# A change to a kernel

A Trainium2 kernel in Tile. Each change is traced through the code before it is run; then its result is given, and at the end why.

## The inputs

From the reference program:

~~~python
D_MODEL = 1024
BATCH = 1
SEQ = 512
DEPTH = 2
GRID_W = 64
NA_HEADS = 8
NA_HEAD_DIM = 64
NA_WIDTH = NA_HEADS * NA_HEAD_DIM
NA_WIN_R = 8
NA_WIN_C = 16
DA_HEADS = 4
DA_HEAD_DIM = 64
DA_V_DIM = 2 * DA_HEAD_DIM
DA_WIDTH = DA_HEADS * DA_V_DIM
MIX_WIDTH = NA_WIDTH + DA_WIDTH
IN_COLS = 4 * NA_WIDTH + 4 * DA_WIDTH
Q_BLOCK = 128
T5_BUCKETS = 32
T5_MAX_EXACT = 8
T5_MAX_DIST = 128
NORM_EPS = 1e-6
SUBLN_EPS = 1e-5
kernel_name = "hybrid_natten_diffattn_encoder"
_drawn_inputs = setup_inputs
def setup_inputs(seed: int = 0) -> dict:
    key = jax.random.key(seed)
    ks = jax.random.split(key, 12)
    f32 = jnp.float32
    x = jax.random.normal(ks[0], (BATCH, SEQ, D_MODEL), f32)
    norm_g = 1.0 + 0.01 * jax.random.normal(ks[1], (DEPTH, D_MODEL), f32)
    w_in = jax.random.normal(ks[2], (DEPTH, D_MODEL, IN_COLS), f32) * D_MODEL ** -0.5
    na_rpb = 0.1 * jax.random.normal(ks[3], (DEPTH, NA_HEADS, 2 * NA_WIN_R - 1, 2 * NA_WIN_C - 1), f32)
    lambda_q1 = 0.1 * jax.random.normal(ks[4], (DEPTH, DA_HEAD_DIM), f32)
    lambda_k1 = 0.1 * jax.random.normal(ks[5], (DEPTH, DA_HEAD_DIM), f32)
    lambda_q2 = 0.1 * jax.random.normal(ks[6], (DEPTH, DA_HEAD_DIM), f32)
    lambda_k2 = 0.1 * jax.random.normal(ks[7], (DEPTH, DA_HEAD_DIM), f32)
    subln_g = 1.0 + 0.01 * jax.random.normal(ks[8], (DEPTH, DA_V_DIM), f32)
    t5_table = 0.1 * jax.random.normal(ks[9], (T5_BUCKETS, DA_HEADS), f32)
    w_out = jax.random.normal(ks[10], (DEPTH, MIX_WIDTH, D_MODEL), f32) * MIX_WIDTH ** -0.5
    final_g = 1.0 + 0.01 * jax.random.normal(ks[11], (D_MODEL,), f32)
    return {"x": x, "norm_g": norm_g, "w_in": w_in, "na_rpb": na_rpb,
            "lambda_q1": lambda_q1, "lambda_k1": lambda_k1,
            "lambda_q2": lambda_q2, "lambda_k2": lambda_k2,
            "subln_g": subln_g, "t5_table": t5_table,
            "w_out": w_out, "final_g": final_g}
def setup_inputs(seed=0):
    import zlib
    import numpy as np
    out = dict(_drawn_inputs(seed))
    spreads = {}
    factors = {'norm_g': 5.848, 'na_rpb': 7.171, 'lambda_q1': 2.965, 'subln_g': 8.0, 'final_g': 5.654}
    for name, (base, spread) in spreads.items():
        noise = np.random.default_rng([zlib.crc32(name.encode()), seed]).standard_normal(out[name].shape)
        drawn = base * np.exp(spread * noise) if base else spread * noise
        out[name] = __import__('jax').numpy.asarray(drawn.astype(out[name].dtype))
    for name, factor in factors.items():
        out[name] = (out[name] * factor).astype(out[name].dtype)
    return out
~~~

## The kernel

This version passes the check below.

~~~python
import math
from contextlib import ExitStack
import concourse.bass as bass
import concourse.tile as tile
from concourse import mybir
from concourse.masks import make_identity
from concourse._compat import with_exitstack
F32 = mybir.dt.float32
F32R = mybir.dt.float32r
AF = mybir.ActivationFunctionType
ALU = mybir.AluOpType
PSUM = bass.MemoryType.PSUM
DRAM = bass.MemoryType.DRAM
P = 128
S = 512
D = 1024
DEPTH = 2
KC = D // P
ROWS = 8
GW = 64
NB = 4
C8 = 8
HW = S + 64
NEG_BIG = 1e30
W4_BUFS = 6
WARM = (7, 2)
WRAW_BUFS = 2
QK_BUFS = 4
ORDER = ("VB0", "QB0", "QB1", "VB1", "QB2", "GB0", "QB3", "VA0", "QA0", "GB1",
         "QA1", "VA1", "QA2", "QA3", "GA0", "GA1")
FILL_B = 5400
FILL_A = 7200
A_TILES = ((0, 1), (1, 1), (2, 1), (0, 3))
A_PV = ((1, 128, 128, 0, 128), (3, 640, 256, 256, 128), (0, 0, 768, 0, 384), (2, 384, 128, 128, 128))
NA_BLOCKS = ((0, (0, 1, 2, 3)), (1, (0, 1, 2, 3)), (3, (2, 3, 0, 1)))
UNITS = tuple(u + str(i) for u in ("VB", "VA", "QB", "QA", "GB", "GA") for i in range(4 if u[0] == "Q" else 2))
T5_EDGES = (1, 2, 3, 4, 5, 6, 7, 8, 12, 16, 23, 32, 46, 64, 91, 512)
def _view(t, off, dims):
    return bass.AP(tensor=t.tensor, offset=t.offset + off, ap=[list(t.ap[0])] + [list(d) for d in dims])
@with_exitstack
def hybrid_encoder(ctx: ExitStack, tc: tile.TileContext, x, norm_g, w_in, na_rpb,
                   lambda_q1, lambda_k1, lambda_q2, lambda_k2,
                   subln_g, t5_table, w_out, final_g, out):
    nc = tc.nc
    const = ctx.enter_context(tc.tile_pool(name="const", bufs=1))
    big = ctx.enter_context(tc.tile_pool(name="big", bufs=2))
    wp = ctx.enter_context(tc.tile_pool(name="wp", bufs=2))
    qk = ctx.enter_context(tc.tile_pool(name="qk", bufs=2))
    w4 = ctx.enter_context(tc.tile_pool(name="w4", bufs=W4_BUFS))
    ypool = ctx.enter_context(tc.tile_pool(name="ypool", bufs=4))
    work = ctx.enter_context(tc.tile_pool(name="work", bufs=2))
    small = ctx.enter_context(tc.tile_pool(name="small", bufs=6))
    dram = ctx.enter_context(tc.tile_pool(name="dram", bufs=1, space=DRAM))
    ps_p = ctx.enter_context(tc.tile_pool(name="ps_p", bufs=3, space=PSUM))
    ps_s = ctx.enter_context(tc.tile_pool(name="ps_s", bufs=2, space=PSUM))
    ps_t = ctx.enter_context(tc.tile_pool(name="ps_t", bufs=2, space=PSUM))
    ps_v = ctx.enter_context(tc.tile_pool(name="ps_v", bufs=1, space=PSUM))
    V, A, G, T = nc.vector, nc.scalar, nc.gpsimd, nc.tensor
    g_first = w4.tile([1, D], F32, name="g_row", tag="w4k")
    A.dma_start(out=g_first, in_=norm_g[0:1, :])
    ident = const.tile([P, P], F32, name="ident")
    make_identity(nc, ident)
    nhalf = const.tile([P, NB], F32, name="nhalf")
    G.memset(nhalf, -0.5)
    ones_r = const.tile([P, 2], F32R, name="ones_r")
    A.activation(out=ones_r, in_=nhalf[:, 0:2], func=AF.Copy, scale=-2.0)
    one_row = const.tile([1, P], F32, name="one_row")
    V.memset(one_row, 1.0)
    def load_raw(src, hf):
        r = wp.tile([P, 4, 256], F32, name="wraw", bufs=WRAW_BUFS)
        nc.sync.dma_start(out=r.rearrange("p k c -> p (k c)"), in_=src[hf])
        return r
    soon = []
    class Weights:
        def __init__(self, seq):
            self.seq = seq
            self.raw = {}
            self.work = []
            self.ready = {}
            self.taken = 0
        def load(self, n, hf):
            if n < len(self.seq):
                self.raw[n, hf] = load_raw(self.seq[n][0], hf)
        def queue(self, n):
            if n >= len(self.seq):
                return
            if self.seq[n][1]:
                wh, wl = (qk.tile([P, 4, S], F32R, name="kt", bufs=2).rearrange("p k (a c) -> p (k a) c", a=2)
                          for _ in range(2))
            else:
                wh = wp.tile([P, KC, 256], F32R, name="wh")
                wl = wp.tile([P, KC, 256], F32R, name="wl")
            self.ready[n] = (wh, wl)
            def hi(i):
                r = self.raw[n, i // 2]
                A.copy(out=wh[:, 2 * i:2 * i + 2, :], in_=r[:, 2 * (i % 2):2 * (i % 2) + 2, :])
            def lo(i):
                r = self.raw[n, i // 2]
                ks = slice(2 * i, 2 * i + 2)
                V.tensor_tensor(out=wl[:, ks, :], in0=r[:, 2 * (i % 2):2 * (i % 2) + 2, :],
                                in1=wh[:, ks, :].bitcast(F32), op=ALU.subtract)
                if i % 2:
                    self.load(n + 1, i // 2)
            for i in range(5):
                self.work.append((n, [lambda i=i: lo(i - 1)] * (i > 0) + [lambda i=i: hi(i)] * (i < 4)))
        def piece(self):
            while soon:
                soon.pop(0)()
            if self.work:
                for f in self.work.pop(0)[1]:
                    f()
        def take(self, ahead=1):
            n = self.taken
            self.taken += 1
            while self.work and self.work[0][0] <= n:
                self.piece()
            for i in range(ahead):
                self.queue(max(self.ready) + 1)
            return self.ready.pop(n) if len(self.ready) > 1 else self.ready[n]
    def bias_b(h):
        y = work.tile([P, 560], F32, name="yb")
        nc.sync.dma_start(out=y, in_=t5_table[h])
        return y
    def bias_a(l, h):
        ba = work.tile([P, 12 * 64], F32, name="ba")
        nc.sync.dma_start(out=ba, in_=na_rpb[l, h])
        return ba
    def lambda_load(l):
        lv = work.tile([P, 4, 64], F32, name="lv", tag="s2", bufs=3)
        for i, t in enumerate((lambda_q1, lambda_k1, lambda_q2, lambda_k2)):
            nc.gpsimd.dma_start(out=lv[:, i, :], in_=t[l:l + 1, :].broadcast_to([P, 64]))
        sg = const.tile([P, 1], F32, name=f"sg{l}")
        nc.gpsimd.dma_start(out=sg, in_=subln_g[l:l + 1, :].rearrange("o d -> d o"))
        return lv, sg
    def lambdas(l, lv, sg):
        pr = work.tile([P, 2, 64], F32, name="pr", tag="s2", bufs=3)
        V.tensor_tensor(out=pr, in0=lv[:, 0::2, :], in1=lv[:, 1::2, :], op=ALU.mult)
        sm = small.tile([P, 2], F32, name="sm", bufs=1)
        V.tensor_reduce(out=sm, in_=pr, axis=mybir.AxisListType.X, op=ALU.add)
        A.activation(out=sm, in_=sm, func=AF.Exp)
        lam_init = 0.8 - 0.6 * math.exp(-0.3 * l)
        nlam = const.tile([P, 1], F32, name=f"nlam{l}")
        V.tensor_tensor(out=nlam, in0=sm[:, 1:2], in1=sm[:, 0:1], op=ALU.subtract)
        V.tensor_scalar_add(nlam, nlam, -lam_init)
        V.tensor_scalar_mul(sg, sg, 0.5 * (1.0 - lam_init))
        return nlam, sg
    def split(ps, oh, ol):
        A.copy(out=oh, in_=ps)
        V.tensor_tensor(out=ol, in0=ps, in1=oh.bitcast(F32), op=ALU.subtract)
    def rstd(ss):
        rs = small.tile([P, 1], F32, name="rs")
        G.tensor_tensor(out=rs, in0=ss, in1=nhalf[:, 0:1], op=ALU.pow)
        return rs
    def norm_stat(xt):
        junk = w4.tile([P, D], F32, name="w4k")
        ss = small.tile([P, 1], F32, name="ss")
        A.activation(out=junk, in_=xt, func=AF.Square, scale=1.0 / 32, accum_out=ss)
        G.tensor_scalar_add(ss, ss, 1e-6)
        return junk, rstd(ss)
    def spread(row):
        gps = [ps_s.tile([P, S], F32, name="st") for _ in range(2)]
        for i, gp in enumerate(gps):
            T.matmul(out=gp, lhsT=one_row, rhs=row[:, i * S:(i + 1) * S], start=True, stop=True)
        return gps
    def norm_scale(xt, gps, xn, rs):
        for hf in range(2):
            cs = slice(hf * S, (hf + 1) * S)
            V.scalar_tensor_tensor(out=xn[:, cs], in0=xt[:, cs], scalar=rs, in1=gps[hf],
                                   op0=ALU.mult, op1=ALU.mult)
    def norm_turn(t, xn):
        c0 = 64 + t * P
        for hf in range(2):
            pt = ps_t.tile([P, 4, P], F32, name="pt")
            for i in range(4):
                kc = 4 * hf + i
                T.transpose(out=pt[:, i, :], in_=xn[:, kc * P:(kc + 1) * P], identity=ident)
            ks = slice(4 * hf, 4 * hf + 4)
            split(pt, hTh[:, ks, c0:c0 + P], hTl[:, ks, c0:c0 + P])
        if t == NB - 1:
            for z in (hTh, hTl):
                nc.sync.dma_start(out=z[:, :, 0:64].bitcast(F32), in_=z[:, :, S:HW].bitcast(F32))
    def norm_apply(t, xt, gps, xn, rs):
        norm_scale(xt, gps, xn, rs)
        norm_turn(t, xn)
    def proj_fm(w, col, c0, done):
        wh, wl = w
        pp = ps_p.tile([P, S], F32, name="pp")
        cs = slice(col, col + P)
        n = 0
        for a, b in ((wh, hTh), (wh, hTl), (wl, hTh)):
            for kc in range(KC):
                T.matmul(out=pp, lhsT=a[:, kc, cs], rhs=b[:, kc, c0:c0 + S],
                         start=(n == 0), stop=(n == 3 * KC - 1))
                n += 1
                if n == 3 * KC:
                    done(pp)
                yield 230
    def proj_tm(w, c0, done):
        wh, wl = w
        pp = ps_p.tile([P, S], F32, name="pp")
        n = 0
        for kc in range(KC):
            for a, b in ((kh, wh), (kh, wl), (kl, wh)):
                T.matmul(out=pp[:, 0:256], lhsT=a[kc][:, c0:c0 + P], rhs=b[:, kc, :],
                         start=(n == 0), stop=(n == 3 * KC - 1))
                n += 1
                if n == 3 * KC:
                    done(pp)
                yield 118
    def evac_q(pp):
        res = []
        for m in range(2):
            q = qk.tile([P, S], F32R, name="qs", bufs=QK_BUFS)
            src = pp[64 * m:64 * m + 64, :]
            A.activation(out=q[0:64], in_=src, func=AF.Copy, scale=0.125)
            V.scalar_tensor_tensor(out=q[64:128], in0=src, scalar=0.125, in1=q[0:64].bitcast(F32),
                                   op0=ALU.mult, op1=ALU.subtract)
            res.append(q)
        return res
    def evac_k(pp, natural, direct=False):
        kt = qk.tile([P, 4, S], F32R, name="kt", bufs=2)
        for m in range(2):
            src = pp[64 * m:64 * m + 64, :]
            if natural:
                src = src.rearrange("p (b r c) -> p b r c", r=ROWS, c=C8)
            for p0 in (0, 64) if direct else (0,):
                kh, kl = kt[p0:p0 + 64, m, :], kt[p0:p0 + 64, 2 + m, :]
                if natural:
                    kh, kl = (z.rearrange("p (r b c) -> p b r c", r=ROWS, c=C8) for z in (kh, kl))
                A.copy(out=kh, in_=src)
                V.tensor_tensor(out=kl, in0=src, in1=kh.bitcast(F32), op=ALU.subtract)
        if not direct:
            soon.append(lambda: A.dma_start(out=kt[64:128].bitcast(F32), in_=kt[0:64].bitcast(F32)))
        return [(kt[:, m, :], kt[:, 2 + m, :]) for m in range(2)]
    def evac_gate(pp):
        th = work.tile([P, S], F32, name="th", bufs=2)
        A.activation(out=th, in_=pp, func=AF.Tanh, scale=0.5)
        u = work.tile([P, S], F32, name="u", bufs=2)
        V.scalar_tensor_tensor(out=u, in0=th, scalar=1.0, in1=pp, op0=ALU.add, op1=ALU.mult)
        return u
    late, later, turns = [], [], []
    def run(jobs):
        while jobs:
            jobs.pop(0)()
    def attn_b(h, q, k, vt, yb, nlam, sg, yout, fill, finished):
        pair = {}
        def weigh(qp):
            if qp == 0:
                pair["pv"] = ps_v.tile([P, S], F32, name="pv")
            pv, (ph, pl) = pair["pv"], pair[qp]
            n = 0
            for kt in range(4):
                for vs, pp in ((0, ph), (0, pl), (1, ph)):
                    T.matmul(out=pv[:, qp * 256:(qp + 1) * 256], lhsT=vt[:, kt, h % 2, vs, :], rhs=pp[:, kt, :],
                             start=(n == 0), stop=(n == 11))
                    n += 1
            if qp == 1:
                close(pv)
        def close(pv):
            sq, su = (work.tile([64, S], F32, name=nm, tag="s2", bufs=3) for nm in ("sq", "su"))
            A.activation(out=sq, in_=pv[0:64], func=AF.Square)
            A.activation(out=su, in_=pv[64:P], func=AF.Square)
            V.tensor_tensor(out=sq, in0=sq, in1=su, op=ALU.add)
            A.activation(out=yout, in_=pv, func=AF.Copy, scale=sg)
            sr = work.tile([P, S], F32R, name="sr", tag="s2", bufs=3)
            A.copy(out=sr[0:64], in_=sq)
            V.tensor_tensor(out=sr[64:P], in0=sq, in1=sr[0:64].bitcast(F32), op=ALU.subtract)
            later.append(lambda: head_norm(pv, sr))
        def head_norm(pv, sr):
            T.matmul(out=pv[0:2, :], lhsT=ones_r, rhs=sr, start=True, stop=True)
            row = work.tile([1, S], F32, name="row", tag="th", bufs=2)
            V.tensor_scalar(out=row, in0=pv[0:1, :], scalar1=1.0 / P, scalar2=1e-5, op0=ALU.mult, op1=ALU.add)
            ms = small.tile([P, 4], F32, name="ms")
            nc.gpsimd.dma_start(out=ms, in_=row.rearrange("o (p a) -> o p a", a=4))
            rs = small.tile([P, 4], F32, name="rsb")
            G.tensor_tensor(out=rs, in0=ms, in1=nhalf, op=ALU.pow)
            rs_d = dram.tile([1, S], F32, name="rs_d", bufs=2)
            nc.gpsimd.dma_start(out=rs_d.rearrange("o (p a) -> (o p) a", a=4), in_=rs)
            rb = work.tile([P, S], F32, name="rb", tag="u", bufs=2)
            nc.gpsimd.dma_start(out=rb, in_=rs_d.broadcast_to([P, S]))
            G.tensor_tensor(out=yout, in0=yout, in1=rb, op=ALU.mult)
            finished()
        for qt in range(4):
            qp, qi = divmod(qt, 2)
            if qi == 0:
                pair[qp] = [w4.tile([P, 4, 256], F32R, name=nm, tag="w4k") for nm in ("pth", "ptl")]
            e = w4.tile([P, 2, S], F32, name="w4k")
            mn = small.tile([P, 2], F32, name="mn")
            z = small.tile([P, 2], F32, name="z")
            sts = []
            for m in range(2):
                st = ps_s.tile([P, S], F32, name="st")
                sts.append(st)
                for i in range(2):
                    T.matmul(out=st, lhsT=q[m][:, qt * P:(qt + 1) * P], rhs=k[m][i], start=(i == 0), stop=(i == 1))
            for m, st in enumerate(sts):
                lt = work.tile([P, S], F32, name="lt", bufs=2)
                V.tensor_tensor_reduce(out=lt, in0=st, in1=yb[:, 48 - 16 * qt:560 - 16 * qt],
                                       scale=-1.0, scalar=3e38, op0=ALU.add, op1=ALU.min,
                                       accum_out=mn[:, m:m + 1])
                A.activation(out=e[:, m, :].rearrange("p (b r c) -> p b r c", r=ROWS, c=C8),
                             in_=lt.rearrange("p (r b c) -> p b r c", r=ROWS, c=C8),
                             func=AF.Exp, bias=mn[:, m:m + 1], scale=-1.0, accum_out=z[:, m:m + 1])
            fill(700)
            run(later)
            W.piece()
            fill(800)
            run(turns)
            rz = small.tile([P, 2], F32, name="rz")
            V.reciprocal(out=rz, in_=z)
            A.activation(out=e[:, 0, :], in_=e[:, 0, :], func=AF.Copy, scale=rz[:, 0:1])
            V.tensor_scalar_mul(rz[:, 1:2], rz[:, 1:2], nlam)
            V.scalar_tensor_tensor(out=e[:, 0, :], in0=e[:, 1, :], scalar=rz[:, 1:2], in1=e[:, 0, :],
                                   op0=ALU.mult, op1=ALU.add)
            W.piece()
            fill(1800)
            run(late)
            W.piece()
            fill(FILL_B - 3300)
            def turn(e=e, qp=qp, qi=qi):
                pt = ps_t.tile([P, 4, P], F32, name="pt")
                for kt in range(4):
                    T.transpose(out=pt[:, kt, :], in_=e[:, 0, kt * P:(kt + 1) * P], identity=ident)
                split(pt, *(z[:, :, qi * P:(qi + 1) * P] for z in pair[qp]))
                if qi == 1:
                    late.append(lambda: weigh(qp))
            turns.append(turn)
    def attn_a(hd, half, q, k, vt, ba, s_out, fill, finished):
        et = w4.tile([P, 4, 256], F32, name="ea", tag="w4k")
        ptt = []
        z = small.tile([P, 4], F32, name="za")
        mn = small.tile([P, 4], F32, name="mna")
        rz = small.tile([P, 4], F32, name="rza")
        sts, es = [], []
        for j, (k0, dk) in enumerate(A_TILES):
            if j % 2 == 0:
                sts.append(ps_s.tile([P, S], F32, name="st"))
            st = sts[-1][:, (j % 2) * 256:(j % 2) * 256 + 256]
            for i in range(2):
                T.matmul(out=st, lhsT=q[:, j * P:(j + 1) * P],
                         rhs=k[i].rearrange("p (t c) -> p t c", c=P)[:, k0:k0 + dk + 1:dk, :],
                         start=(i == 0), stop=(i == 1))
        for j in range(4):
            st = sts[j // 2][:, (j % 2) * 256:(j % 2) * 256 + 256]
            e = et[:, j, :]
            es.append(e)
            i0 = (0, 4, 4, 8)[j]
            V.tensor_tensor_reduce(out=e, in0=st, in1=ba[:, 64 * i0:64 * i0 + 256],
                                   scale=-1.0, scalar=3e38, op0=ALU.add, op1=ALU.min, accum_out=mn[:, j:j + 1])
            A.activation(out=e, in_=e, func=AF.Exp, bias=mn[:, j:j + 1], scale=-1.0, accum_out=z[:, j:j + 1])
        fill(700)
        run(later)
        W.piece()
        fill(800)
        run(turns)
        for j in range(0, 4, 2):
            V.reciprocal(out=rz[:, j:j + 2], in_=z[:, j:j + 2])
            V.tensor_scalar_mul(es[j], es[j], rz[:, j:j + 1])
            A.activation(out=es[j + 1], in_=es[j + 1], func=AF.Copy, scale=rz[:, j + 1:j + 2])
        W.piece()
        fill(2600)
        run(late)
        W.piece()
        fill((FILL_A - 4100) // 2)
        W.piece()
        fill((FILL_A - 4100) // 2)
        def turn():
            ptt.extend(w4.tile([P, 8, P], F32R, name=nm, tag="w4k") for nm in ("pth", "ptl"))
            for g in range(2):
                pt = ps_t.tile([P, 4, P], F32, name="pt")
                for i in range(4):
                    T.transpose(out=pt[:, i, :], in_=es[2 * g + i // 2][:, (i % 2) * P:(i % 2 + 1) * P], identity=ident)
                split(pt, *(z[:, 4 * g:4 * g + 4, :] for z in ptt))
            late.append(weigh)
        turns.append(turn)
        def weigh():
            pv = ps_v.tile([P, S], F32, name="pv")
            for n, (t, o, d, q0, dq) in enumerate(A_PV):
                for i, pp in enumerate(ptt):
                    T.matmul(out=_view(pv, q0, [[dq, 2], [1, P]]), lhsT=vt[:, t, hd % 4, :],
                             rhs=_view(pp, o, [[d, 2], [1, P]]),
                             start=(n == 0 and i == 0), stop=(n == 3 and i == 1))
            tmp = work.tile([P, S], F32, name="tmpa", tag="s2", bufs=3)
            lo = 64 * half
            hi = 64 - lo
            A.activation(out=tmp[lo:lo + 64], in_=pv[hi:hi + 64], func=AF.Copy, scale=0.5)
            V.scalar_tensor_tensor(out=s_out[lo:lo + 64], in0=pv[lo:lo + 64], scalar=0.5, in1=tmp[lo:lo + 64],
                                   op0=ALU.mult, op1=ALU.add)
            finished()
    seq = []
    for l in range(DEPTH):
        seq += [(w_in[l, UNITS.index(u)], False) for u in ORDER if u in UNITS]
        seq += [(w_out[l, i], i == 3) for i in range(4)]
    W = Weights(seq)
    def norm_gain(src):
        g = w4.tile([P, D], F32, name="g_bc", tag="w4k")
        nc.sync.dma_start(out=g, in_=src.broadcast_to([P, D]))
        return [g[:, 0:S], g[:, S:D]]
    xs_d = dram.tile([NB, P, D], F32, name="xs_d")
    def x_load(t):
        xi = ypool.tile([P, D], F32, name="y")
        nc.sync.dma_start(out=xi, in_=x[t])
        return xi
    def behind(i, p):
        if p is not None:
            tc.add_manual_dep(i, p, mybir.DependencyInfo(mybir.DependencyClass.NoSync,
                                                         mybir.DependencyReason.DATA), reason="order")
    def pinned(start):
        last = {}
        for i in nc.cur_bb.bb.instructions[start:]:
            behind(i, last.get(i.engine))
            last[i.engine] = i.name
        return last
    def held(start, last):
        for i in nc.cur_bb.bb.instructions[start:]:
            behind(i, last.get(i.engine))
    mark = len(nc.cur_bb.bb.instructions)
    xt = [x_load(0)]
    raws = [load_raw(W.seq[0][0], 0)]
    xt.append(x_load(1))
    raws.append(load_raw(W.seq[0][0], 1))
    xt += [x_load(t) for t in range(2, NB)]
    hTh, hTl = (const.tile([P, KC, HW], F32R, name=nm) for nm in ("hTh", "hTl"))
    def warm(n):
        wm = ps_v.tile([P, S], F32, name="pv")
        for i in range(n):
            T.matmul(out=wm[:, 0:P], lhsT=ident, rhs=ident, start=True, stop=True)
    warm(WARM[0])
    gps = spread(g_first)
    warm(WARM[1])
    kh = [hTh[:, i] for i in range(KC)]
    kl = [hTl[:, i] for i in range(KC)]
    w = [wp.tile([P, KC, 256], F32R, name=nm) for nm in ("wh", "wl")]
    lo, hi = slice(0, 4), slice(4, 8)
    def conv0(ks, r):
        A.copy(out=w[0][:, ks, :], in_=r)
        G.tensor_tensor(out=w[1][:, ks, :], in0=r, in1=w[0][:, ks, :].bitcast(F32), op=ALU.subtract)
    ns = [norm_stat(xt[0])]
    conv0(lo, raws[0])
    ns.append(norm_stat(xt[1]))
    norm_apply(0, xt[0], gps, *ns[0])
    conv0(hi, raws[1])
    ns.append(norm_stat(xt[2]))
    vb0 = big.tile([P, NB, 2, 2, P], F32R, name="v")
    def vb0_evac(t, pp):
        split(pp[:, 0:256].rearrange("p (h d) -> p h d", h=2), vb0[:, t, :, 0, :], vb0[:, t, :, 1, :])
    for hf in range(2):
        W.load(1, hf)
    W.queue(1)
    W.taken = 1
    def vb0_part(pp, t, hs, b, first):
        for k0 in (0, 4):
            for h in hs:
                for kc in range(k0, k0 + 4):
                    T.matmul(out=pp[:, 0:256], lhsT=h[kc][:, 64 + t * P:64 + t * P + P], rhs=b[:, kc, :],
                             start=(first and h is kh and kc == 0), stop=(not first and kc == KC - 1))
    for t in range(NB):
        pp = ps_p.tile([P, S], F32, name="pp")
        vb0_part(pp, t, (kh, kl), w[0], True)
        if t + 1 < NB:
            norm_apply(t + 1, xt[t + 1], gps, *ns[t + 1])
        vb0_part(pp, t, (kh,), w[1], False)
        if t == 0:
            ns.append(norm_stat(xt[3]))
        if t:
            W.piece()
            W.piece()
        vb0_evac(t, pp)
    loads = [lambda_load(l) for l in range(DEPTH)]
    lams = []
    for l in range(DEPTH):
        yp = {i: ypool.tile([P, 2, S], F32, name="y") for i in (2, 3, 0, 1)}
        ys = [yp[i // 2][:, i % 2, :] for i in range(8)]
        vs = {"VB0": vb0} if l == 0 else {}
        qks, gate, out_done = {}, {}, {}
        def finished(c, parts):
            out_done[c] = out_done.get(c, 0) + 1
            if out_done[c] == parts:
                out_done[c] = True
                gated(c)
        def gated(c):
            if out_done.get(c) is True and c in gate:
                G.tensor_tensor(out=ys[c], in0=ys[c], in1=gate.pop(c), op=ALU.mult)
        def keep_gate(c, pp):
            gate[c] = evac_gate(pp)
            gated(c)
        def unit(u):
            kind, i = u[:2], int(u[2])
            if u in vs:
                return
            w = W.take()
            if kind in ("VB", "VA"):
                nh, c0 = (2, 64) if kind == "VB" else (4, 0)
                v = big.tile([P, NB, nh, 2, 256 // nh], F32R, name="v")
                for t in range(NB):
                    yield from proj_tm(w, c0 + t * P, lambda pp, t=t: split(
                        pp[:, 0:256].rearrange("p (h d) -> p h d", h=nh), v[:, t, :, 0, :], v[:, t, :, 1, :]))
                vs[u] = v
            elif kind in ("QB", "QA"):
                qq = []
                yield from proj_fm(w, 0, 64, lambda pp: qq.extend(evac_q(pp)))
                nat = kind == "QB"
                yield from proj_fm(w, P, 64 if nat else 0, lambda pp: qks.update({u: (qq, evac_k(pp, nat, u == "QB0"))}))
            else:
                c = 2 * i + (4 if kind == "GB" else 0)
                for m in range(2):
                    yield from proj_fm(w, m * P, 64, lambda pp, m=m: keep_gate(c + m, pp))
        def units():
            for u in ORDER:
                yield from unit(u)
        flow = units()
        def fill(ns):
            while ns > 0:
                step = next(flow, None)
                if step is None:
                    return
                ns -= step
        def fill_with_weights(ns):
            while ns > 0:
                W.piece()
                fill(min(ns, 2300))
                ns -= 2300
        if l:
            fill_with_weights(48 * 118)
            turn()
            fill_with_weights(48 * 118)
        fill_with_weights(24 * 230)
        if l == 0:
            lams = [lambdas(i, *loads[i]) for i in range(DEPTH)]
        yb = bias_b(0)
        fill_with_weights(24 * 230)
        nlam, sg = lams[l]
        fill_with_weights(24 * 230)
        for h in range(4):
            b, yb = yb, (bias_b(h + 1) if h < 3 else None)
            if h == 3:
                ba = bias_a(l, 0)
            attn_b(h, *qks["QB%d" % h], vs["VB%d" % (h // 2)], b, nlam, sg, ys[4 + h], fill,
                   lambda h=h: finished(4 + h, 1))
        yTh, yTl = ([None] * 4, [None] * 4)
        def y_split(c):
            i = c // 2
            if c % 2 == 0:
                for z, nm in ((yTh, "yTh"), (yTl, "yTl")):
                    z[i] = w4.tile([P, 2, S], F32R, name=nm, tag="yT" if i > 1 else "w4k", bufs=4 if i > 1 else W4_BUFS)
            split(ys[c], yTh[i][:, c % 2, :], yTl[i][:, c % 2, :])
        for hd in range(8):
            b, ba = ba, (bias_a(l, hd + 1) if hd < 7 else None)
            p, half = divmod(hd, 2)
            q, k = qks["QA%d" % p]
            if hd >= 4:
                y_split(hd)
            attn_a(hd, half, q[half], k[half], vs["VA%d" % (p // 2)].rearrange("p t h s d -> p t h (s d)"),
                   b, ys[p], fill, lambda p=p: finished(p, 2))
        fill(1 << 30)
        run(later)
        run(turns)
        last = l == DEPTH - 1
        xt = [None] * NB
        def residual(t):
            if l == 0:
                xt[t] = x_load(t)
            else:
                xt[t] = ypool.tile([P, D], F32, name="y")
                nc.sync.dma_start(out=xt[t], in_=xs_d[t])
        residual(0)
        residual(1)
        sst = small.tile([P, NB, 2], F32, name="sst", bufs=1)
        def half_k(z):
            return z.rearrange("p (k a) c -> p k (a c)", a=2)
        def out_part(pp, t, half, ws):
            wh, wl = ws
            for kc in range(4):
                k = 4 * (1 - half) + kc
                for i, (a, b) in enumerate(((yTh, wh), (yTh, wl), (yTl, wh))):
                    T.matmul(out=pp, lhsT=a[k // 2][:, k % 2, t * P:(t + 1) * P], rhs=b[:, kc, :],
                             start=(half + kc + i == 0), stop=(half == 1 and kc == 3 and i == 2))
                W.piece() if kc % 2 else None
        def out_sum(pp, t, un):
            cs = slice(un * S, (un + 1) * S)
            V.tensor_tensor(out=xt[t][:, cs], in0=pp, in1=xt[t][:, cs], op=ALU.add)
            A.activation(out=pp, in_=xt[t][:, cs], func=AF.Square, scale=1.0 / 32,
                         accum_out=sst[:, t, un:un + 1])
            if last:
                V.tensor_tensor(out=xn[t][:, cs], in0=xt[t][:, cs], in1=gps[un], op=ALU.mult)
        pps = [ps_p.tile([P, S], F32, name="pp") for _ in range(3)]
        ws = [half_k(z) for z in W.take()]
        out_part(pps[0], 0, 0, ws)
        run(late)
        out_part(pps[1], 1, 0, ws)
        for c in (0, 1):
            y_split(c)
        out_part(pps[2], 2, 0, ws)
        for c in (2, 3):
            y_split(c)
        residual(2)
        residual(3)
        gps = norm_gain(final_g.rearrange("(o d) -> o d", o=1) if last else norm_g[l + 1:l + 2, :])
        xn = [x2[:, i, :] for x2 in [big.tile([P, 2, D], F32, name="xn", tag="v") for _ in range(2)] for i in range(2)]
        pps.append(ps_v.tile([P, S], F32, name="pv"))
        out_part(pps[3], 3, 0, ws)
        ws = [half_k(z) for z in W.take(2)]
        for t in range(NB):
            out_part(pps[t], t, 1, ws)
            out_sum(pps[t], t, 0)
        ws = [[half_k(z) for z in W.take(0)]]
        ws.append([half_k(z) for z in W.take()])
        for t in range(NB):
            pp = ps_p.tile([P, S], F32, name="pp")
            for half in range(2):
                out_part(pp, t, half, ws[half])
            out_sum(pp, t, 1)
            ss = small.tile([P, 1], F32, name="ss")
            V.tensor_scalar(out=ss, in0=sst[:, t, 0:1], scalar1=sst[:, t, 1:2], scalar2=1e-6,
                            op0=ALU.add, op1=ALU.add)
            rs = rstd(ss)
            if last:
                A.activation(out=xn[t][:, 0:384], in_=xn[t][:, 0:384], func=AF.Copy, scale=rs)
                V.tensor_scalar_mul(xn[t][:, 384:D], xn[t][:, 384:D], rs)
                for p0 in (0, 64):
                    nc.sync.dma_start(out=out[t, p0:p0 + 64], in_=xn[t][p0:p0 + 64])
            else:
                norm_scale(xt[t], gps, xn[t], rs)
                nc.sync.dma_start(out=xs_d[t], in_=xt[t])
                if t:
                    norm_turn(t - 1, xn[t - 1])
        turn = None if last else lambda z=xn[NB - 1]: norm_turn(NB - 1, z)
    pinned(mark)
_INS = ['x', 'norm_g', 'w_in', 'na_rpb', 'lambda_q1', 'lambda_k1', 'lambda_q2', 'lambda_k2',
        'subln_g', 't5_table', 'w_out', 'final_g']
_OUTS = [((4, 128, 1024), 'float32')]
def _blocked(x):
    return x.reshape(8, 8, 8, 1024).transpose(1, 0, 2, 3).reshape(4, 128, 1024)
def _raster(y):
    return y.reshape(8, 8, 8, 1024).transpose(1, 0, 2, 3).reshape(1, 512, 1024)
def _halves(w):
    k = w.shape[0] // 256
    return w.reshape(2, k, 128, w.shape[1]).transpose(0, 2, 1, 3).reshape(2, 128, 1024)
def _pack_in(w):
    import numpy as np
    base = {"VB": 3072, "VA": 1024, "GB": 3584, "GA": 1536}
    res = []
    for u in UNITS:
        i, c = int(u[2]), base.get(u[:2])
        if c is None:
            c = (2048 if u[1] == "B" else 0) + 128 * i
            res.append(_halves(np.concatenate([w[:, c:c + 128], w[:, c + 512:c + 640]], axis=1)))
        else:
            res.append(_halves(w[:, c + 256 * i:c + 256 * i + 256]))
    return np.stack(res)
def _pack_out(w):
    import numpy as np
    return np.stack([_halves(w[r:r + 512, c:c + 512]) for c in (0, 512) for r in (512, 0)])
def _na_bias(rpb):
    import numpy as np
    res = np.full((8, 3, 2, 8, 8, 4, 8, 8), -NEG_BIG, np.float32)
    for n, (jq, blocks) in enumerate(NA_BLOCKS):
        for bq in range(2):
            for cq in range(8):
                c = 16 * jq + 8 * bq + cq
                cs = min(max(c - 8, 0), 48)
                for i, b in enumerate(blocks):
                    for ck in range(8):
                        k = 16 * jq - 8 + 8 * b + ck
                        if cs <= k < cs + 16:
                            for rq in range(8):
                                for rk in range(8):
                                    res[:, n, bq, rq, cq, i, rk, ck] = rpb[:, rk - rq + 7, k - c + 15]
    return res.transpose(0, 2, 3, 4, 1, 5, 6, 7).reshape(8, 128, 768)
def _t5_bias(table):
    import numpy as np
    p = np.arange(128)
    rel = np.arange(560)[None, :] - 48 - (64 * (p // 8 % 8) + 8 * (p // 64) + p % 8)[:, None]
    bucket = sum((np.abs(rel) >= e).astype(np.int64) for e in T5_EDGES) + 16 * (rel > 0)
    return np.ascontiguousarray(table[bucket].transpose(2, 0, 1))
def _layout(name, a):
    import numpy as np
    a = np.asarray(a)
    if name == "x":
        return _blocked(a[0])
    if name == "t5_table":
        return _t5_bias(a)
    per_layer = {"w_in": _pack_in, "w_out": _pack_out, "na_rpb": _na_bias}.get(name)
    return a if per_layer is None else np.stack([per_layer(z) for z in a])
def kernel(**inputs):
    import numpy as _np
    import concourse.bacc as _bacc
    import concourse.tile as _tile
    from concourse import mybir as _mybir
    from concourse.bass_utils import run_bass_kernel_spmd as _run
    nc = _bacc.Bacc("TRN2", target_bir_lowering=False, num_devices=1)
    arrays, args = {}, []
    for name in _INS:
        a = _np.ascontiguousarray(_layout(name, inputs[name]))
        arrays[f"in_{name}_dram"] = a
        args.append(nc.dram_tensor(f"in_{name}_dram", a.shape, _mybir.dt.from_np(a.dtype), kind="ExternalInput").ap())
    for i, (shape, dtype) in enumerate(_OUTS):
        dt = _mybir.dt.from_np(_np.dtype(dtype))
        args.append(nc.dram_tensor(f"out_{i}_dram", shape, dt, kind="ExternalOutput").ap())
    with _tile.TileContext(nc, schedule_with_timeline_sim=True) as tc:
        hybrid_encoder(tc, *args)
    r = _run(nc, [arrays], core_ids=[0])
    return _raster(r.results[0]["out_0_dram"])
~~~

## The check

Each version is built for the chip and then run in the instruction-level simulator with its race detector on. The run must end, and the outputs must be finite and agree with the reference within bounds. A version can fail by a data race, a semaphore race, a deadlock, NaN or inf, wrong values, a read of memory that it has not written, or a refusal by the build. The simulator fills memory that was never written with NaN and refuses most reads of bytes that still belong to an earlier tile. Tile gives a tile its slot at its first write; tiles of one tag take their slots in the order in which the code first writes them, while other ready work may be reordered; a deadlock over slots is found when the kernel is built.

## Change 1, to the kernel above

~~~diff
--- before.py
+++ after.py
@@ -27,7 +27,7 @@
 WRAW_BUFS = 2
 QK_BUFS = 4
 ORDER = ("VB0", "QB0", "QB1", "VB1", "QB2", "GB0", "QB3", "VA0", "QA0", "GB1",
-         "QA1", "VA1", "QA2", "QA3", "GA0", "GA1")
+         "QA1", "QA2", "VA1", "QA3", "GA0", "GA1")
 FILL_B = 5400
 FILL_A = 7200
 A_TILES = ((0, 1), (1, 1), (2, 1), (0, 3))
@@ -276,14 +276,12 @@
             G.tensor_tensor(out=rs, in0=ms, in1=nhalf, op=ALU.pow)
             rs_d = dram.tile([1, S], F32, name="rs_d", bufs=2)
             nc.gpsimd.dma_start(out=rs_d.rearrange("o (p a) -> (o p) a", a=4), in_=rs)
-            rb = work.tile([P, S], F32, name="rb", tag="u", bufs=2)
+            rb = work.tile([P, S], F32, name="rb", bufs=1)
             nc.gpsimd.dma_start(out=rb, in_=rs_d.broadcast_to([P, S]))
             G.tensor_tensor(out=yout, in0=yout, in1=rb, op=ALU.mult)
             finished()
         for qt in range(4):
             qp, qi = divmod(qt, 2)
-            if qi == 0:
-                pair[qp] = [w4.tile([P, 4, 256], F32R, name=nm, tag="w4k") for nm in ("pth", "ptl")]
             e = w4.tile([P, 2, S], F32, name="w4k")
             mn = small.tile([P, 2], F32, name="mn")
             z = small.tile([P, 2], F32, name="z")
@@ -303,6 +301,7 @@
                              func=AF.Exp, bias=mn[:, m:m + 1], scale=-1.0, accum_out=z[:, m:m + 1])
             fill(700)
             run(later)
+            run(late)
             W.piece()
             fill(800)
             run(turns)
@@ -314,10 +313,11 @@
                                    op0=ALU.mult, op1=ALU.add)
             W.piece()
             fill(1800)
-            run(late)
             W.piece()
             fill(FILL_B - 3300)
             def turn(e=e, qp=qp, qi=qi):
+                if qi == 0:
+                    pair[qp] = [w4.tile([P, 4, 256], F32R, name=nm, tag="w4k") for nm in ("pth", "ptl")]
                 pt = ps_t.tile([P, 4, P], F32, name="pt")
                 for kt in range(4):
                     T.transpose(out=pt[:, kt, :], in_=e[:, 0, kt * P:(kt + 1) * P], identity=ident)
@@ -348,22 +348,22 @@
             V.tensor_tensor_reduce(out=e, in0=st, in1=ba[:, 64 * i0:64 * i0 + 256],
                                    scale=-1.0, scalar=3e38, op0=ALU.add, op1=ALU.min, accum_out=mn[:, j:j + 1])
             A.activation(out=e, in_=e, func=AF.Exp, bias=mn[:, j:j + 1], scale=-1.0, accum_out=z[:, j:j + 1])
-        fill(700)
+        fill(400)
         run(later)
         W.piece()
-        fill(800)
+        fill(2400)
+        run(late)
+        fill(300)
         run(turns)
         for j in range(0, 4, 2):
             V.reciprocal(out=rz[:, j:j + 2], in_=z[:, j:j + 2])
             V.tensor_scalar_mul(es[j], es[j], rz[:, j:j + 1])
             A.activation(out=es[j + 1], in_=es[j + 1], func=AF.Copy, scale=rz[:, j + 1:j + 2])
         W.piece()
-        fill(2600)
-        run(late)
+        fill((FILL_A - 3100) // 2)
         W.piece()
-        fill((FILL_A - 4100) // 2)
+        fill((FILL_A - 3100) // 2)
         W.piece()
-        fill((FILL_A - 4100) // 2)
         def turn():
             ptt.extend(w4.tile([P, 8, P], F32R, name=nm, tag="w4k") for nm in ("pth", "ptl"))
             for g in range(2):
@@ -554,6 +554,7 @@
                    b, ys[p], fill, lambda p=p: finished(p, 2))
         fill(1 << 30)
         run(later)
+        run(late)
         run(turns)
         last = l == DEPTH - 1
         xt = [None] * NB
~~~

### Trace

1. The diff, hunk by hunk.
- `ORDER`: "QA2" now precedes "VA1". This alters the order of weights, and where the first writes of `qs` (4 slots), `kt` (2) and `v` (2) fall relative to each other.
- `head_norm`: `rb` leaves tag "u" for its own tag, one [128,512] F32 slot.
- `attn_b`: `pair[qp]` (tag w4k) is created inside `turn` when `qi == 0`.
- `attn_b`: `run(late)` moves from after `fill(1800)` to directly after `run(later)`.
- `attn_a`: the fills become 400, 2400, 300, 2050, 2050. `run(late)` moves before `run(turns)`.
- After the head loop, a `run(late)` is added before `run(turns)`.

2. Does the extra 2048 bytes fit? In bytes per partition: const 38080 (hTh and hTl 36864, ident and one_row 1024, six small tiles at 32); big 16384; wp 8192+32768=40960; qk 16384+8192=24576; w4 24576+16384=40960; ypool 16384; work 4480+6144+6144+4096+4096+4096+2048=31104; small 60 slots and two singles at 32, 1984. The sum is 210432. The Trainium skill (SBUF) gives about 208 KiB usable, so about 2,400 bytes remain. What `make_identity` allocates is not printed. The operand kinds of `rb` are as before: a DMA writes it and G reads it in SBUF.

3. Order rules for slots. `pinned(mark)` at the end chains every instruction of an engine after its predecessor, so each queue runs in code order. A first write whose slot is still held stalls its engine. It deadlocks only if the holder's remaining readers depend on that stalled engine.

4. Positions of `flow` in layer 0. A tm step costs 118, an fm step 230. Before head 0, 72 steps finish QB0 and half of QB1. `attn_b` takes 26 fm steps or 47 tm steps per qt.
- Head 0 ends at QB2 step 27.
- Head 1: GB0 5, GB0 31, QB3 9, QB3 35.
- Head 2: VA0 24, VA0 71, QA0 12, QA0 38.
- Head 3: GB1 16, GB1 42, QA1 20, QA1 46.
- hd0 ends at QA2 31, hd1 at VA1 32, hd2 at VA1 96, hd3 at QA3 33, hd4 at GA0 18, hd5 at GA1 3, hd6 at GA1 36; hd7 finishes.
Layer 1 starts head 0 two fm steps further on (head 2 qt0 ends at VA0 28, hd0 at QA2 33).

5. Does delaying `weigh` hold `vb0` too long? `v` has two slots: vb0, VB1, then VA0 on vb0's slot. VA0's first `split` comes at step 24, in the last fill of head 2 qt0. The last reader of vb0 is head 1's `weigh(1)`. Its `turn` runs in head 2 qt0, and it now runs from `run(late)` in qt1, so the write stands in code before the read.
A stalls at `A.copy(out=oh, in_=ps)`, and V stalls at the following subtract. PE must then reach the weigh alone. It runs the qt1 scores, whose `st` slots were drained by qt0's `V.tensor_tensor_reduce` before the stall. It then runs VA0 steps 25 to 30 into a `pp` whose slot QB3's q evacuation freed earlier, and then `weigh`.
The weigh needs `pair[1]`, written by `split` in qt0's `run(turns)`, also before the stall, and `pv`, held since head 1 qt3. Nothing on that path needs A or V past the stall. PE finishes, vb0 is released, and A resumes: a delay, not a cycle. Layer 1 is the same, with steps 25 to 34.

6. VA1 takes VB1's slot. VB1's last reader is head 3's `weigh(1)`: its turn runs in hd0, its weigh in hd1's `run(late)`. In layer 0 that is QA2 step 44 and in layer 1 step 46. VA1 step 24 follows in hd1's last fills. The new `ORDER` puts the write after the read.

7. The earlier QA2 against `qs`. QA2's q tiles take QA0's two slots. QA2 step 24 falls in hd0's final fill in layer 0, and at the end of the preceding fill in layer 1. `q[0]` of QA0 was read by hd0's scores. `q[1]` is read by `lhsT=q[:, j * P:(j + 1) * P]` in hd1, which is later in code. So the second `A.activation(out=q[0:64]...)` stalls A, and V behind it.
PE goes on with QA2 steps 25 to 31 (33 in layer 1) on weights already converted, and into the `pp` slot of QA1's q, already evacuated. hd1's scores then need `st` slots, drained in hd0, and QA0's kt, copied long before. PE passes and the slot opens. Again a stall without a cycle.

8. QA2's `kt` takes QA0's slot. Step 48 is in hd1 after the hd1 scores, the last readers. Its `soon` DMA is issued at the next `W.piece()`, well before hd4. QA3's q (step 24 in hd3) comes after hd3's scores, which are the last to read QA1. QA3's kt comes in hd4.

9. Is `pv` (one slot) consistent? In `attn_b`, `weigh(0)` runs at qt3, `weigh(1)` at the next head's qt1, and `head_norm` at qt2. The next head's `weigh(0)` comes at qt3, after it. For head 3, `weigh(1)` is in hd1 and `head_norm` in hd2's `run(later)`, before hd0's weigh in hd2's `run(late)`. Tag s2 follows: `sr` is read in `head_norm` before the next `sq` or `tmpa` takes its slot.

10. Tag w4k, six slots. The first writes run e0, e1, P0, L0, e2, e3, P1, L1. P0 and L0 are read at qt3's `run(late)`, before P1 and L1 are written in qt3's `run(turns)`. At most four are live. In `attn_a`, hd1 holds et0, et1 and head 3's pair; the weigh frees the pair before `ptt` is written. At the tail the added `run(late)` does hd6's weigh before hd7's `ptt`; hd7's weigh runs at the later `run(late)`. `y_split` then writes four tiles and `g_bc` a fifth.

11. Is `pair[qp]` written before use? `turn` with `qi == 0` always precedes `qi == 1`, and `qp` is bound as a default. Each half of columns is written by one turn, and the weigh is queued only after the second.

12. Gates in tag u: c=4 and c=5 are held until heads 0 and 1 finish (head 1 qt2, head 2 qt2). c=6 and c=7 arrive in head 3, after both. c=0 arrives in hd5 after hd1's weigh in hd3. c=1 arrives after hd3's weigh in hd5. c=3 takes c=1's released slot. `rb`'s single slot is read on G before the next head's DMA writes it.

13. Values: `ys[7]` is finished in hd2, before `y_split(7)`; `ys[2]` in hd7; `ys[3]` after `out_part(pps[0]...)`, before `y_split(3)`. `vs["VA1"]` is set when the generator resumes in hd3 (layer 0) or hd2 (layer 1), before hd4 looks it up. The arithmetic and weight order stay paired, as `seq` is built from `ORDER`.

14. Forecast: no fault was found. The riskiest new access is VA0's write over vb0's slot ahead of the last weigh in code; the qt1 `run(late)`, reachable by PE without A or V, closes it. QA2's second q tile is the next. What remains is the narrow space margin and scheduler handling of those two stalls. The version should pass.

Verdict before the run: it passes the check (chance of passing: 82 in 100).

### Result

The version passed the check. It also gave the right result on a Trainium2 chip.

## Why change 1 passed

A near version deadlocked:

~~~text
DeadlockException: Deadlock detected!
Tile wraw_1960 (needed by I-1961, InstDMACopy from kernel.py::71) is waiting for a slot of tag 'wraw' (without tag= or offset=, a tile's tag is its name) of pool 'wp' (bufs=2); all of that tag's slots are held by wraw_1796, wraw_1829.
Tile v_1875 (needed by I-1901, InstTensorCopy from kernel.py::148) is waiting for a slot of tag 'v' (without tag= or offset=, a tile's tag is its name) of pool 'big' (bufs=2); all of that tag's slots are held by v_1210, v_575.
[cut]
~~~

From that version to this one:

~~~diff
--- before.py
+++ after.py
@@ -28,5 +28,5 @@
 QK_BUFS = 4
 ORDER = ("VB0", "QB0", "QB1", "VB1", "QB2", "GB0", "QB3", "VA0", "QA0", "GB1",
-         "QA1", "VA1", "QA2", "QA3", "GA0", "GA1")
+         "QA1", "QA2", "VA1", "QA3", "GA0", "GA1")
 FILL_B = 5400
 FILL_A = 7200
@@ -277,5 +277,5 @@
             rs_d = dram.tile([1, S], F32, name="rs_d", bufs=2)
             nc.gpsimd.dma_start(out=rs_d.rearrange("o (p a) -> (o p) a", a=4), in_=rs)
-            rb = work.tile([P, S], F32, name="rb", tag="u", bufs=2)
+            rb = work.tile([P, S], F32, name="rb", bufs=1)
             nc.gpsimd.dma_start(out=rb, in_=rs_d.broadcast_to([P, S]))
             G.tensor_tensor(out=yout, in0=yout, in1=rb, op=ALU.mult)
~~~

Easiest place to break: VA1's `v` tile, which takes VB1's slot. VB1's last reader is head 3's `weigh(1)`; its `turn` runs in hd0, its weigh in hd1's `run(late)`. `"QA1", "QA2", "VA1"` puts VA1's step 24 in hd1's last fill in layer 0 (14, then 32) and layer 1 (18, then 36), after that weigh.

The near version has `"QA1", "VA1", "QA2"`. From QA1 step 46, hd0's `fill(400)` finishes QA1, `fill(2400)` gives 21 VA1 steps and `fill(300)` three: step 24 exactly, before `run(turns)`. Its `split` then waits for VB1's release, while the turn that release needs stands behind it on the same in-order queue. The message says so: `v_1875`, needed by an InstTensorCopy, waits while `v_1210` and `v_575` (likely VA0 and VB1) hold both slots. `wraw_1960` is likely a follower.

The `rb` line counts too. In layer 1, GB1 stands at 44 before head 3 qt2; `fill(700)` reaches 48, so c=6 and c=7 would hold both "u" slots before head 2's `rb`, which c=6 needs (not run alone). Its own tag removes this.

The rule, from message and code: with each queue pinned in code order, a waiting write needs at least one slot of its tag whose release does not depend on work queued behind that write.

The trace in hindsight. Step 6 decided it: it placed VB1's last weigh before VA1's step 24, and the recounts (44 and 46, 32, 96) hold. Step 12 closed the "u" tag with `rb` outside it, though it did not count what the shared tag would have done in layer 1. The step 2 total, 210432 bytes with about 2,400 left, recounts; what `make_identity` allocates was not printed, and the build's acceptance settles that doubt. The pass also settles that the stalls of steps 5 and 7 are delays, not cycles, for the builder; the separate chip run gave the right result.

To carry over. When a change delays a tile's last reader, recount in every layer whether the next tile of that tag is first written before the work that reader still needs on the same engine's in-order queue.
